# Output projection: first two 512-column blocks computed together from 1024-wide weight loads, with the contraction split into two 64-row halves over four PSUM banks

A Trainium2 kernel in Tile, reviewed for correctness before it was run.

## The reference

~~~python
import jax, jax.numpy as jnp
from jax import lax
import numpy as np
D_MODEL = 2048
BATCH = 1
SEQ = 256
DEPTH = 1
HEAD_DIM = 128
N_HEADS_A = 8
N_HEADS_B = 8
D_A = N_HEADS_A * HEAD_DIM
D_B = N_HEADS_B * HEAD_DIM
D_MIX = D_A + D_B
IDX_HEADS = 16
IDX_DIM = 64
DSA_TOPK_MAX = 256
MOBA_BLOCK = 256
MOBA_TOPK_MAX = 3
DSA_Q_CHUNK = 64
MOBA_Q_CHUNK = 16
RMS_EPS = 1e-6
NEG_INF = -1e30
COL_WIDTHS = [D_A, D_A, D_A, D_A,
              IDX_HEADS * IDX_DIM, IDX_DIM, IDX_HEADS,
              D_B, D_B, D_B, D_B]
D_IN = sum(COL_WIDTHS)
COL_SPLITS = [int(s) for s in np.cumsum(COL_WIDTHS)[:-1]]
kernel_name = "hybrid_dsa_moba_adaln_block"
def _rms_norm(x, g):
    xf = x.astype(jnp.float32)
    y = xf * lax.rsqrt(jnp.mean(xf * xf, axis=-1, keepdims=True) + RMS_EPS)
    return (y * g.astype(jnp.float32)).astype(x.dtype)
def _alibi_slopes(n):
    return jnp.asarray(2.0 ** (-8.0 * np.arange(1, n + 1) / n), dtype=jnp.float32)
def _dsa_attention(q, k, v, q_idx, k_idx, w_idx, slopes):
    B, L, H, Dh = q.shape
    top_k = min(DSA_TOPK_MAX, L // 4)
    n_chunks = L // DSA_Q_CHUNK
    key_pos = jnp.arange(L)
    gather = jax.vmap(lambda t, i: t[i])
    def to_chunks(t):
        return jnp.swapaxes(t.reshape((B, n_chunks, DSA_Q_CHUNK) + t.shape[2:]), 0, 1)
    def chunk_fn(args):
        start, qc, qic, wc = args
        q_pos = start + jnp.arange(DSA_Q_CHUNK)
        logits = jnp.einsum('bqhd,bsd->bqhs', qic, k_idx).astype(jnp.float32) * IDX_DIM ** -0.5
        score = jnp.einsum('bqh,bqhs->bqs', wc.astype(jnp.float32), jax.nn.relu(logits)) * IDX_HEADS ** -0.5
        causal = key_pos[None, :] <= q_pos[:, None]
        score = jnp.where(causal[None], score, NEG_INF)
        _, sel = lax.top_k(score, top_k)
        valid = sel <= q_pos[None, :, None]
        k_sel = gather(k, sel)
        v_sel = gather(v, sel)
        s = jnp.einsum('bqhd,bqkhd->bqhk', qc, k_sel).astype(jnp.float32) * Dh ** -0.5
        dist = (q_pos[None, :, None] - sel).astype(jnp.float32)
        s = s - slopes[None, None, :, None] * dist[:, :, None, :]
        s = jnp.where(valid[:, :, None, :], s, NEG_INF)
        p = jax.nn.softmax(s, axis=-1).astype(v.dtype)
        return jnp.einsum('bqhk,bqkhd->bqhd', p, v_sel)
    starts = jnp.arange(n_chunks) * DSA_Q_CHUNK
    out = lax.map(chunk_fn, (starts, to_chunks(q), to_chunks(q_idx), to_chunks(w_idx)))
    return jnp.swapaxes(out, 0, 1).reshape(B, L, H, Dh)
def _moba_attention(q, k, v, slopes):
    B, L, H, Dh = q.shape
    nb = -(-L // MOBA_BLOCK)
    Lp = nb * MOBA_BLOCK
    pad = ((0, 0), (0, Lp - L), (0, 0), (0, 0))
    kp = jnp.pad(k, pad)
    vp = jnp.pad(v, pad)
    qp = jnp.pad(q, pad)
    scale = Dh ** -0.5
    offs = jnp.arange(MOBA_BLOCK)
    qb = qp.reshape(B, nb, MOBA_BLOCK, H, Dh)
    kb = kp.reshape(B, nb, MOBA_BLOCK, H, Dh)
    vb = vp.reshape(B, nb, MOBA_BLOCK, H, Dh)
    s_self = jnp.einsum('bnqhd,bnshd->bnhqs', qb, kb).astype(jnp.float32) * scale
    rel = offs[:, None] - offs[None, :]
    s_self = s_self - slopes[:, None, None] * rel.astype(jnp.float32)
    s_self = jnp.where(rel >= 0, s_self, NEG_INF)
    lse_self = jax.nn.logsumexp(s_self, axis=-1)
    p_self = jnp.exp(s_self - lse_self[..., None]).astype(v.dtype)
    o_self = jnp.einsum('bnhqs,bnshd->bnqhd', p_self, vb).reshape(B, Lp, H, Dh)[:, :L]
    lse_self = jnp.swapaxes(lse_self, 2, 3).reshape(B, Lp, H)[:, :L]
    top_k = min(MOBA_TOPK_MAX, nb - 1)
    if top_k == 0:
        return o_self.astype(q.dtype)
    k_mean = jnp.mean(kb.astype(jnp.float32), axis=2)
    gate = jnp.einsum('bthd,bnhd->bthn', q.astype(jnp.float32), k_mean)
    q_blk = jnp.arange(L) // MOBA_BLOCK
    past = jnp.arange(nb)[None, :] < q_blk[:, None]
    gate = jnp.where(past[None, :, None, :], gate, NEG_INF)
    _, sel = lax.top_k(gate, top_k)
    k_bh = jnp.transpose(kb, (0, 3, 1, 2, 4))
    v_bh = jnp.transpose(vb, (0, 3, 1, 2, 4))
    bi = jnp.arange(B)[:, None, None, None]
    hi = jnp.arange(H)[None, None, :, None]
    n_chunks = L // MOBA_Q_CHUNK
    def to_chunks(t):
        return jnp.swapaxes(t.reshape((B, n_chunks, MOBA_Q_CHUNK) + t.shape[2:]), 0, 1)
    def chunk_fn(args):
        start, qc, sc = args
        q_pos = start + jnp.arange(MOBA_Q_CHUNK)
        valid = sc < (q_pos // MOBA_BLOCK)[None, :, None, None]
        k_g = k_bh[bi, hi, sc]
        v_g = v_bh[bi, hi, sc]
        s = jnp.einsum('bqhd,bqhjsd->bqhjs', qc, k_g).astype(jnp.float32) * scale
        key_pos = sc[..., None] * MOBA_BLOCK + offs
        dist = (q_pos[None, :, None, None, None] - key_pos).astype(jnp.float32)
        s = s - slopes[None, None, :, None, None] * dist
        s = jnp.where(valid[..., None], s, NEG_INF)
        s = s.reshape(B, MOBA_Q_CHUNK, H, top_k * MOBA_BLOCK)
        lse = jax.nn.logsumexp(s, axis=-1)
        p = jnp.exp(s - lse[..., None]).astype(v.dtype).reshape(B, MOBA_Q_CHUNK, H, top_k, MOBA_BLOCK)
        o = jnp.einsum('bqhjs,bqhjsd->bqhd', p, v_g)
        return o, lse
    starts = jnp.arange(n_chunks) * MOBA_Q_CHUNK
    o_hist, lse_hist = lax.map(chunk_fn, (starts, to_chunks(q), to_chunks(sel)))
    o_hist = jnp.swapaxes(o_hist, 0, 1).reshape(B, L, H, Dh)
    lse_hist = jnp.swapaxes(lse_hist, 0, 1).reshape(B, L, H)
    lse = jnp.logaddexp(lse_self, lse_hist)
    w_self = jnp.exp(lse_self - lse)[..., None]
    w_hist = jnp.exp(lse_hist - lse)[..., None]
    return (o_self * w_self + o_hist * w_hist).astype(q.dtype)
def _hybrid_layer(x, c, w_ada, b_ada, g_norm, w_in, q_norm_a, k_norm_a, k_norm_idx,
                  q_norm_b, k_norm_b, w_out):
    B, L, _ = x.shape
    mod = jax.nn.silu(c) @ w_ada + b_ada
    shift, scale, gate = jnp.split(mod, 3, axis=-1)
    h = _rms_norm(x, g_norm) * (1.0 + scale[:, None, :]) + shift[:, None, :]
    proj = h @ w_in
    qa, ka, va, za, q_idx, k_idx, w_idx, qb, kb, vb, zb = jnp.split(proj, COL_SPLITS, axis=-1)
    heads_a = (B, L, N_HEADS_A, HEAD_DIM)
    heads_b = (B, L, N_HEADS_B, HEAD_DIM)
    qa = _rms_norm(qa.reshape(heads_a), q_norm_a)
    ka = _rms_norm(ka.reshape(heads_a), k_norm_a)
    va = va.reshape(heads_a)
    q_idx = q_idx.reshape(B, L, IDX_HEADS, IDX_DIM)
    k_idx = _rms_norm(k_idx, k_norm_idx)
    qb = _rms_norm(qb.reshape(heads_b), q_norm_b)
    kb = _rms_norm(kb.reshape(heads_b), k_norm_b)
    vb = vb.reshape(heads_b)
    ya = _dsa_attention(qa, ka, va, q_idx, k_idx, w_idx, _alibi_slopes(N_HEADS_A))
    yb = _moba_attention(qb, kb, vb, _alibi_slopes(N_HEADS_B))
    ya = ya.reshape(B, L, D_A) * jax.nn.silu(za)
    yb = yb.reshape(B, L, D_B) * jax.nn.silu(zb)
    y = jnp.concatenate([ya, yb], axis=-1) @ w_out
    return x + gate[:, None, :] * y
def setup_inputs(seed: int = 0) -> dict:
    key = jax.random.key(seed)
    ks = jax.random.split(key, 12)
    nrm = jax.random.normal
    x = nrm(ks[0], (BATCH, SEQ, D_MODEL), jnp.float32)
    c = nrm(ks[1], (BATCH, D_MODEL), jnp.float32)
    w_ada = nrm(ks[2], (DEPTH, D_MODEL, 3 * D_MODEL), jnp.float32) * (0.5 * D_MODEL ** -0.5)
    b_ada = 0.01 * nrm(ks[3], (DEPTH, 3 * D_MODEL), jnp.float32)
    g_norm = 1.0 + 0.02 * nrm(ks[4], (DEPTH, D_MODEL), jnp.float32)
    w_in = nrm(ks[5], (DEPTH, D_MODEL, D_IN), jnp.float32) * D_MODEL ** -0.5
    q_norm_a = 1.0 + 0.02 * nrm(ks[6], (DEPTH, HEAD_DIM), jnp.float32)
    k_norm_a = 1.0 + 0.02 * nrm(ks[7], (DEPTH, HEAD_DIM), jnp.float32)
    k_norm_idx = 1.0 + 0.02 * nrm(ks[8], (DEPTH, IDX_DIM), jnp.float32)
    q_norm_b = 1.0 + 0.02 * nrm(ks[9], (DEPTH, HEAD_DIM), jnp.float32)
    k_norm_b = 1.0 + 0.02 * nrm(ks[10], (DEPTH, HEAD_DIM), jnp.float32)
    w_out = nrm(ks[11], (DEPTH, D_MIX, D_MODEL), jnp.float32) * D_MIX ** -0.5
    return {"x": x, "c": c, "w_ada": w_ada, "b_ada": b_ada, "g_norm": g_norm, "w_in": w_in,
            "q_norm_a": q_norm_a, "k_norm_a": k_norm_a, "k_norm_idx": k_norm_idx,
            "q_norm_b": q_norm_b, "k_norm_b": k_norm_b, "w_out": w_out}
def reference(x, c, w_ada, b_ada, g_norm, w_in, q_norm_a, k_norm_a, k_norm_idx,
              q_norm_b, k_norm_b, w_out):
    for i in range(DEPTH):
        x = _hybrid_layer(x, c, w_ada[i], b_ada[i], g_norm[i], w_in[i], q_norm_a[i], k_norm_a[i],
                          k_norm_idx[i], q_norm_b[i], k_norm_b[i], w_out[i])
    return x
_drawn_inputs = setup_inputs
def setup_inputs(seed=0):
    import zlib
    import numpy as np
    out = dict(_drawn_inputs(seed))
    spreads = {}
    factors = {'b_ada': 7.178,
     'g_norm': 5.366,
     'q_norm_a': 8.0,
     'k_norm_a': 8.0,
     'k_norm_idx': 7.349,
     'q_norm_b': 8.0,
     'k_norm_b': 8.0}
    for name, (base, spread) in spreads.items():
        noise = np.random.default_rng([zlib.crc32(name.encode()), seed]).standard_normal(out[name].shape)
        drawn = base * np.exp(spread * noise) if base else spread * noise
        out[name] = __import__('jax').numpy.asarray(drawn.astype(out[name].dtype))
    for name, factor in factors.items():
        out[name] = (out[name] * factor).astype(out[name].dtype)
    return out
~~~

## The kernel before

This version passed the check below.

~~~python
from contextlib import ExitStack, contextmanager
import concourse.bass as bass
import concourse.tile as tile
from concourse import mybir
from concourse.masks import make_identity
from concourse._compat import with_exitstack
F32 = mybir.dt.float32
F32R = mybir.dt.float32r
AF = mybir.ActivationFunctionType
ALU = mybir.AluOpType
P = 128
L = 256
D = 2048
KT = D // P
DIN = 9296
HD = 128
EPS = 1e-6
BIG = 2.56e32
NEG = -1e30
DONE = -3e38
TOPK = 64
COLS = {
    "i0": (4096, 384), "i1": (4480, 384), "i2": (4864, 336),
    "qa0": (0, 512), "qa1": (512, 512), "ka0": (1024, 512), "ka1": (1536, 512),
    "va0": (2048, 512), "va1": (2560, 512), "za0": (3072, 512), "za1": (3584, 512),
    "qb0": (5200, 512), "qb1": (5712, 512), "kb0": (6224, 512), "kb1": (6736, 512),
    "vb0": (7248, 512), "vb1": (7760, 512), "zb0": (8272, 512), "zb1": (8784, 512),
}
QUADS = ["b0", "b1", "a0", "a1"]
FINAL = ["i2", "i0", "i1"] + [c + q for q in QUADS for c in "zqkv"]
ORDER = ([c + q for q in QUADS[1:] for c in "zqkv"] + ["i2", "i0", "i1"] + [c + QUADS[0] for c in "zqkv"])
EDGES = [0, 1] + list(range(2, KT + 1, 2))
CHUNKS = list(zip(EDGES, EDGES[1:]))
NC = len(CHUNKS)
ADA_AT, ADA_FIRST, ADA_GAP, ADA_LAG, GATE_AT, GATE_GAP = 4, 4, 5.5, 2, 150, 8
NO_WAIT = mybir.DependencyInfo(mybir.DependencyClass.NoSync, mybir.DependencyReason.DATA)
@with_exitstack
def hybrid_block(ctx: ExitStack, tc: tile.TileContext, x, cols, w_ada_t, w_in, w_out, out):
    nc = tc.nc
    consts = ctx.enter_context(tc.tile_pool(name="consts", bufs=1))
    hp = ctx.enter_context(tc.tile_pool(name="hp", bufs=27))
    up = ctx.enter_context(tc.tile_pool(name="up", bufs=37))
    rawp = ctx.enter_context(tc.tile_pool(name="rawp", bufs=4))
    wsp = ctx.enter_context(tc.tile_pool(name="wsp", bufs=4))
    work = ctx.enter_context(tc.tile_pool(name="work", bufs=2))
    psum = ctx.enter_context(tc.tile_pool(name="psum", bufs=1, space=bass.MemoryType.PSUM))
    def u_tile(name, dt=F32, shape=(P, 512)):
        return up.tile(list(shape), dt, tag="u", name=name)
    def h_tile(name, dt=F32):
        return hp.tile([P, L], dt, tag="h", name=name)
    def mm_tile(name):
        return psum.tile([P, 512], F32, tag="mm", bufs=4, name=name)
    def ps_tile(tag, name):
        return psum.tile([P, 512], F32, tag=tag, bufs=1, name=name)
    last_on = {}
    @contextmanager
    def in_order():
        traced = nc.cur_bb.bb.instructions
        n = len(traced)
        yield
        for ins in traced[n:]:
            if ins.engine in last_on:
                tc.add_manual_dep(ins, last_on[ins.engine].name, NO_WAIT, reason="in_order")
            last_on[ins.engine] = ins
    cc = consts.tile([P, 85], F32, name="cc")
    nc.sync.dma_start(cc, cols)
    ident = consts.tile([P, P], F32, name="ident")
    make_identity(nc, ident)
    mhalf = consts.tile([P, 8], F32, name="mhalf")
    nc.vector.memset(mhalf, -0.5)
    dist_i = work.tile([P, 384], mybir.dt.int32, name="dist_i", tag="at", bufs=4)
    nc.gpsimd.iota(dist_i[:, :P], pattern=[[-1, P]], base=0, channel_multiplier=1)
    nc.gpsimd.iota(dist_i[:, P:], pattern=[[-1, L]], base=P, channel_multiplier=1)
    dist = consts.tile([P, 384], F32, name="dist")
    nc.vector.tensor_copy(dist, dist_i)
    sc = consts.tile([P, 384], F32, name="sc")
    nc.gpsimd.memset(sc, 0.0)
    for lo, n, b in ((0, P, 0), (P, L, P)):
        for tl, fill in ((dist, BIG), (sc, NEG)):
            nc.gpsimd.affine_select(out=tl[:, lo:lo + n], in_=tl[:, lo:lo + n], pattern=[[-1, n]],
                                    compare_op=ALU.is_ge, fill=fill, base=b, channel_multiplier=1)
    dista = consts.tile([P, 384], F32, name="dista")
    c_col, bmod, gcol, bgate = cc[:, 0:16], cc[:, 16:48], cc[:, 48:64], cc[:, 69:85]
    kidx_col = cc[:, 68:69]
    s_col = consts.tile([P, 16], F32, name="s_col")
    tnh = consts.tile([P, 16], F32, name="tnh")
    nc.scalar.activation(tnh, c_col, AF.Tanh, scale=0.5)
    nc.vector.scalar_tensor_tensor(s_col, tnh, 1.0, c_col, op0=ALU.add, op1=ALU.mult)
    nc.vector.tensor_scalar(s_col, s_col, 0.5, None, op0=ALU.mult)
    s_row = consts.tile([P, D], F32, name="s_row")
    for n in range(4):
        pt = mm_tile(f"pts{n}")
        for k in range(4):
            nc.tensor.transpose(pt[:, k * P:(k + 1) * P], s_col[:, 4 * n + k:4 * n + k + 1].to_broadcast([P, P]),
                                ident)
        with in_order():
            nc.vector.tensor_copy(s_row[:, n * 512:(n + 1) * 512], pt)
    for k0, k1 in CHUNKS:
        one = bmod[:, k0 + k1:2 * k1]
        nc.gpsimd.tensor_scalar(one, one, 1.0, None, op0=ALU.add)
    gneg = {}
    for i, g in enumerate("ab"):
        gt = consts.tile([P, 1], F32, name=f"gneg{g}")
        nc.vector.scalar_tensor_tensor(gt, cc[:, 64 + 2 * i:65 + 2 * i], -(HD ** -0.5),
                                       cc[:, 65 + 2 * i:66 + 2 * i], op0=ALU.mult, op1=ALU.mult)
        gneg[g] = gt
    def rsqrt(dst, ssq, n):
        nc.gpsimd.tensor_scalar(dst, ssq, 1.0 / n, EPS, op0=ALU.mult, op1=ALU.add)
        nc.gpsimd.tensor_tensor(dst, dst, mhalf[:, :dst.shape[1]], op=ALU.pow)
    w_in_r = w_in.rearrange("(k p) n -> p k n", p=P)
    w_out_r = w_out.rearrange("(k p) n -> p k n", p=P)
    loads = []
    def ada_loads(c):
        ls = [dict(kind="ada", c=c, col=s * KT + k, to=("mod", c, s * (k1 - k0) + k - k0), h=(0, D))
              for k0, k1 in [CHUNKS[c]] for k in range(k0, k1) for s in range(2)]
        ls[-1]["end"] = c
        return ls
    def w_load(src, g, c0, w, kts, kset, first, last, start, final):
        return dict(kind="w", src=src, g=g, c0=c0, w=w, kts=kts, kset=kset, first=first, last=last,
                    start=start, final=final)
    loads += ada_loads(0)
    half = dict(loads[-1])
    loads[-1]["h"], half["h"], half["to"] = (0, D // 2), (D // 2, D), ("mod", 0, "half")
    del loads[-1]["end"]
    loads.append(half)
    ada = [ld for c in range(1, NC) for ld in ada_loads(c)]
    gates = [dict(kind="ada", col=2 * KT + j, to=("gate", j // 4, j % 4), h=(0, D)) for j in range(KT)]
    for n in range(4):
        gates[4 * n + 3]["end"] = NC + n
    known, ready = CHUNKS[0][1], []
    pos = {g: 0 for g in ORDER}
    n_kt, ada_at, gate_at = 0, ADA_AT, GATE_AT
    def between():
        nonlocal ada_at, gate_at
        if ada and n_kt >= ada_at:
            for _ in range(ADA_FIRST if ada_at == ADA_AT else 1):
                ld = ada.pop(0)
                loads.append(ld)
                if "end" in ld:
                    ready.append((n_kt + ADA_LAG, CHUNKS[ld["end"]][1]))
            ada_at += ADA_GAP
        elif gates and n_kt >= gate_at:
            loads.append(gates.pop(0))
            gate_at += GATE_GAP
    turn = list(ORDER)
    while turn:
        while ready and (ready[0][0] <= n_kt or known == pos[turn[0]]):
            known = ready.pop(0)[1]
            if known == KT:
                turn.sort(key=FINAL.index)
        g = turn.pop(0)
        c0, w = COLS[g]
        seg0, end = pos[g], known
        assert end > seg0
        gs = [c + g[1:] for c in "zqkv"]
        if g[0] == "z" and end == seg0 + 1 and [pos[o] for o in gs] == 4 * [seg0]:
            between()
            turn = [o for o in turn if o not in gs]
            members = [w_load(w_in_r, o, COLS[o][0], 512, [seg0], "h", True, True, seg0 == 0, end == KT)
                       for o in gs]
            loads.append(dict(kind="quad", quad=g[1:], k=seg0, members=members))
            n_kt += 4
            for o in gs:
                pos[o] = end
                if end < KT:
                    turn.append(o)
            continue
        for k in range(seg0, end, 4):
            n = min(4, end - k)
            between()
            loads.append(w_load(w_in_r, g, c0, w, list(range(k, k + n)), "h", k == seg0, k + n == end,
                                seg0 == 0, end == KT))
            n_kt += n * w / 512
        pos[g] = end
        if end < KT:
            turn.append(g)
    loads += gates
    yk = {"b0": range(8, 12), "b1": range(12, 16), "a0": range(0, 4), "a1": range(4, 8)}
    seq = [(0, QUADS[:3]), (1, QUADS[:3]), (0, QUADS[3:]), (1, QUADS[3:]), (2, QUADS), (3, QUADS)]
    for n, qs in seq:
        for q in qs:
            loads.append(w_load(w_out_r, f"o{n}", n * 512, 512, list(yk[q]), "y", q == QUADS[0],
                                q == QUADS[-1], True, True))
    n_start = 2 * CHUNKS[0][1] + 1
    loads.insert(n_start - 1, loads.pop(n_start))
    n_issued = 0
    late = []
    def issue(upto):
        nonlocal n_issued
        while n_issued < min(upto, len(loads)):
            ld = loads[n_issued]
            raw = rawp.tile([P, 2048], F32, tag="raw", name=f"raw{n_issued}")
            if ld["kind"] == "ada":
                h0, h1 = ld["h"]
                ld["v"] = raw[:, :h1 - h0]
                nc.sync.dma_start(ld["v"], w_ada_t[ld["col"] * P:(ld["col"] + 1) * P, h0:h1])
                while late:
                    nc.sync.dma_start(*late.pop(0))
            elif ld["kind"] == "quad":
                q, k = ld["quad"], ld["k"]
                base, off = 0 if q[0] == "a" else COLS["qb0"][0], 512 * int(q[1])
                v = raw.rearrange("p (c n) -> p c n", n=512)
                src = w_in[k * P:(k + 1) * P, base:base + 4096].rearrange("p (c n) -> p c n", n=1024)
                first_c = (COLS[ld["members"][0]["g"]][0] - base - off) // 1024
                if n_issued == n_start - 1:
                    nc.sync.dma_start(v[:, first_c:first_c + 1, :], src[:, first_c:first_c + 1, off:off + 512])
                    rest = [(lo, hi) for lo, hi in ((first_c + 1, 4), (0, first_c)) if hi > lo]
                    late.extend((v[:, lo:hi, :], src[:, lo:hi, off:off + 512]) for lo, hi in rest)
                else:
                    nc.sync.dma_start(v, src[:, :, off:off + 512])
                for m in ld["members"]:
                    c = (COLS[m["g"]][0] - base - off) // 1024
                    m["v"] = v[:, c:c + 1, :]
            else:
                kts, w = ld["kts"], ld["w"]
                v = raw[:, :len(kts) * w].rearrange("p (k n) -> p k n", n=w)
                nc.sync.dma_start(v, ld["src"][:, kts[0]:kts[-1] + 1, ld["c0"]:ld["c0"] + w])
                ld["v"] = v
            n_issued += 1
    mod = {}
    def gemv(ld):
        kind, c, i = ld["to"]
        if (kind, c) not in mod:
            mod[kind, c] = work.tile([P, 8], F32, name=f"m{kind}{c}", tag="m" + kind)
        i = 7 if i == "half" else i
        h0, h1 = ld["h"]
        nc.vector.tensor_tensor_reduce(out=ld["v"], in0=ld["v"], in1=s_row[:, h0:h1], scale=1.0, scalar=0.0,
                                       op0=ALU.mult, op1=ALU.add, accum_out=mod[kind, c][:, i:i + 1])
        if "end" in ld:
            ada_done.append(ld["end"])
    ada_done = []
    subs = []
    for li, ld in enumerate(loads):
        for m in ld.get("members", [ld] if ld["kind"] == "w" else []):
            n = len(m["kts"])
            parts = [(o, min(o + 2, n)) for o in range(0, n, 2)]
            for o, e in parts:
                subs.append(dict(li=li, ld=m, o=o, e=e, first=m["first"] and o == 0, last=m["last"] and e == n))
    next_load = 0
    def cast_hi(j):
        nonlocal next_load
        if j >= len(subs):
            return
        sb = subs[j]
        while next_load <= sb["li"]:
            issue(next_load + 4)
            if loads[next_load]["kind"] == "ada":
                gemv_todo.append(loads[next_load])
            next_load += 1
        flush_gemv()
        ld = sb["ld"]
        v = ld["v"][:, sb["o"]:sb["e"], :]
        n, w = v.shape[1], v.shape[2]
        hi = wsp.tile([P, 2, 512], F32R, tag="wh", name=f"wh{j}")
        nc.scalar.activation(hi[:, :n, :w], v, AF.Copy)
        sb["hi"] = hi
    def cast_lo(j):
        if j >= len(subs):
            return
        sb = subs[j]
        v = sb["ld"]["v"][:, sb["o"]:sb["e"], :]
        n, w = v.shape[1], v.shape[2]
        lo = wsp.tile([P, 2, 512], F32R, tag="wl", name=f"wl{j}")
        nc.vector.tensor_tensor(lo[:, :n, :w], v, sb["hi"][:, :n, :w].bitcast(F32), op=ALU.subtract)
        sb["lo"] = lo
    gemv_todo = []
    def flush_gemv():
        while gemv_todo:
            gemv(gemv_todo.pop(0))
    issue(1)
    xt = []
    for t in range(2):
        for j in range(4):
            xx = u_tile(f"x_{t}_{j}")
            nc.sync.dma_start(xx, x[t * P:(t + 1) * P, j * 512:(j + 1) * 512])
            xt.append(xx)
    ssx = consts.tile([P, 8], F32, name="ssx")
    rx = consts.tile([P, 2], F32, name="rx")
    def x_norm(t):
        for j in range(4):
            junk = work.tile([P, 512], F32, name=f"junkx{t}{j}", tag="big", bufs=2)
            with in_order():
                nc.scalar.activation(junk, xt[4 * t + j], AF.Square, accum_out=ssx[:, 4 * t + j:4 * t + j + 1])
        r = rx[:, t:t + 1]
        with in_order():
            nc.vector.tensor_reduce(r, ssx[:, 4 * t:4 * t + 4], axis=mybir.AxisListType.X, op=ALU.add)
            rsqrt(r, r, D)
    def x_scale(j):
        for t in range(2):
            if j == 0 and t == 1:
                nc.gpsimd.tensor_scalar(xt[4 * t + j], xt[4 * t + j], rx[:, t:t + 1], 0.0, op0=ALU.mult, op1=ALU.add)
            else:
                nc.scalar.activation(xt[4 * t + j], xt[4 * t + j], AF.Copy, scale=rx[:, t:t + 1])
    xnT, ptx = {}, {}
    def x_transpose(k2):
        pt = ptx[k2] = ps_tile(("tr", "s", "pt", "pv")[k2 % 4], f"ptx{k2}")
        for t in range(2):
            for i in range(2):
                k = 2 * k2 + i
                nc.tensor.transpose(pt[:, i * L + t * P:i * L + (t + 1) * P],
                                    xt[4 * t + k // 4][:, (k % 4) * P:(k % 4 + 1) * P], ident)
    def x_gain(k):
        xnT[k] = h_tile(f"xnT{k}")
        nc.scalar.activation(xnT[k], ptx[k // 2][:, k % 2 * L:(k % 2 + 1) * L], AF.Copy, scale=gcol[:, k:k + 1])
    hhi, hlo = {}, {}
    def start_mod():
        m = 2 * CHUNKS[0][1] - 1
        ss = mod["mod", 0]
        nc.vector.tensor_tensor(ss[:, :m], ss[:, :m], bmod[:, :m], op=ALU.add)
    def build_h(b):
        k0, k1 = CHUNKS[b]
        n = k1 - k0
        ss = mod["mod", b]
        if b == 0:
            m = 2 * n - 1
            nc.vector.scalar_tensor_tensor(ss[:, m:m + 1], ss[:, 7:8], ss[:, m:m + 1], bmod[:, m:m + 1],
                                           op0=ALU.add, op1=ALU.add)
        else:
            nc.vector.tensor_tensor(ss[:, :2 * n], ss[:, :2 * n], bmod[:, 2 * k0:2 * k1], op=ALU.add)
        for i in range(n):
            k = k0 + i
            sh, am = ss[:, i:i + 1], ss[:, n + i:n + i + 1]
            hhi[k] = h_tile(f"hhi{k}", F32R)
            if b == 0:
                nc.scalar.activation(hhi[k], xnT[k], AF.Identity, bias=sh, scale=am)
                nc.vector.tensor_scalar(xnT[k], xnT[k], am, sh, op0=ALU.mult, op1=ALU.add)
            else:
                nc.scalar.activation(xnT[k], xnT[k], AF.Identity, bias=sh, scale=am)
                nc.scalar.activation(hhi[k], xnT[k], AF.Copy)
            hlo[k] = h_tile(f"hlo{k}", F32R)
            nc.vector.tensor_tensor(hlo[k], xnT[k], hhi[k].bitcast(F32), op=ALU.subtract)
        yield 0
    gate_bc = {}
    def build_gate(n):
        gz = mod["gate", n]
        nc.vector.tensor_tensor(gz[:, :4], gz[:, :4], bgate[:, 4 * n:4 * n + 4], op=ALU.add)
        pm = ps_tile("pv", f"pgate{n}")
        for k in range(4):
            nc.tensor.transpose(pm[:, k * P:(k + 1) * P], gz[:, k:k + 1].to_broadcast([P, P]), ident)
        gate_bc[n] = u_tile(f"gate{n}")
        nc.scalar.activation(gate_bc[n], pm, AF.Copy)
        yield 0
    proj = {}
    quad = {}
    yT = {}
    kiT = consts.tile([P, L], F32, name="kiT")
    w2 = consts.tile([P, 32], F32, name="w2")
    sm = consts.tile([P, 64], F32, name="sm")
    def idx_k():
        for t in range(2):
            src = proj["i2", t]
            junk = work.tile([P, P], F32, name=f"junki{t}", tag="junk")
            nc.scalar.activation(junk[:, :64], src[:, 256:320], AF.Square, accum_out=sm[:, t:t + 1])
            nc.vector.tensor_scalar(w2[:, 16 * t:16 * t + 16], src[:, 320:336], 2.0 ** -5, None, op0=ALU.mult)
        rsqrt(sm[:, 2:4], sm[:, 0:2], 64)
        yield 0
        kk = work.tile([P, 384], F32, name="kk", tag="at", bufs=4)
        for t in range(2):
            for j in range(2):
                nc.scalar.activation(kk[:, t * P + j * 64:t * P + j * 64 + 64], proj["i2", t][:, 256:320],
                                     AF.Copy, scale=sm[:, 2 + t:3 + t])
        yield 0
        pt = ps_tile("pt", "ptk")
        for t in range(2):
            nc.tensor.transpose(pt[:, t * P:(t + 1) * P], kk[:, t * P:(t + 1) * P], ident)
        nc.scalar.activation(kiT, pt[:, :L], AF.Copy, scale=kidx_col)
        yield 0
    def idx_pair(p):
        yield ("need", [f"i{p // 3}"])
        g, c = f"i{p // 3}", (p % 3) * P
        pt = ps_tile("tr", f"ptq{p}")
        for t in range(2):
            nc.tensor.transpose(pt[:, t * P:(t + 1) * P], proj[g, t][:, c:c + P], ident)
        qi = work.tile([P, L], F32, name=f"qi{p}", tag="qi")
        nc.scalar.activation(qi, pt[:, :L], AF.Copy)
        yield 0
        for j in range(2):
            h = 2 * p + j
            ps = ps_tile("s" if j == 0 else "pv", f"lg{h}")
            r0 = 64 * j
            nc.tensor.matmul(ps[:, :P], qi[r0:r0 + 64, :P], kiT[r0:r0 + 64, :P], start=True, stop=True)
            nc.tensor.matmul(ps[:, P:384], qi[r0:r0 + 64, P:], kiT[r0:r0 + 64, :], start=True, stop=True)
            rl = work.tile([P, 384], F32, name=f"rl{h}", tag="at", bufs=4)
            nc.scalar.activation(rl, ps[:, :384], AF.Relu)
            for t, lo, hi in ((0, 0, P), (1, P, 384)):
                nc.vector.scalar_tensor_tensor(sc[:, lo:hi], rl[:, lo:hi], w2[:, 16 * t + h:16 * t + h + 1],
                                               sc[:, lo:hi], op0=ALU.mult, op1=ALU.add)
        yield 0
    def idx_top():
        m8 = work.tile([P, 16], F32, name="m8", tag="m8")
        for r in range(TOPK // 8):
            for t, lo, hi in ((0, 0, P), (1, P, 384)):
                nc.vector.max(m8[:, 8 * t:8 * t + 8], sc[:, lo:hi])
            for t, lo, hi in ((0, 0, P), (1, P, 384)):
                nc.vector.match_replace(out=sc[:, lo:hi], in_to_replace=m8[:, 8 * t:8 * t + 8],
                                        in_values=sc[:, lo:hi], imm_value=DONE)
            yield 0
        nc.vector.tensor_scalar(dista, sc, DONE * 0.5, BIG, op0=ALU.is_ge, op1=ALU.mult)
        nc.vector.tensor_tensor(dista, dista, dist, op=ALU.add)
        yield 0
    def chain(*gs):
        for g in gs:
            yield from g
    def prep(q, c):
        ssq = quad.setdefault((q, c), work.tile([P, 16], F32, name=f"ss{c}{q}", tag="ss", bufs=3))
        for t in range(2):
            for h in range(4):
                junk = work.tile([P, P], F32, name=f"j{c}{q}{t}{h}", tag="junk")
                nc.scalar.activation(junk, proj[c + q, t][:, h * HD:(h + 1) * HD], AF.Square,
                                     accum_out=ssq[:, 4 * t + h:4 * t + h + 1])
        rsqrt(ssq[:, 8:16], ssq[:, 0:8], HD)
        yield 1
        for t in range(2):
            for h in range(4):
                s = proj[c + q, t][:, h * HD:(h + 1) * HD]
                nc.scalar.activation(s, s, AF.Copy, scale=ssq[:, 8 + 4 * t + h:9 + 4 * t + h])
        yield 0
    def prep_z(q):
        for t in range(2):
            z = proj["z" + q, t]
            th = work.tile([P, 512], F32, name=f"th{q}{t}", tag="big", bufs=2)
            nc.scalar.activation(th, z, AF.Tanh, scale=0.5)
            nc.vector.scalar_tensor_tensor(z, th, 1.0, z, op0=ALU.add, op1=ALU.mult)
            yield 0
    def head(q, h):
        hs = slice(h * HD, (h + 1) * HD)
        hid = int(q[1]) * 4 + h
        name = f"{q}{h}"
        pt = ps_tile("tr", "tr" + name)
        for i, c in enumerate("qk"):
            for t in range(2):
                nc.tensor.transpose(pt[:, i * L + t * P:i * L + (t + 1) * P], proj[c + q, t][:, hs], ident)
        qk = work.tile([P, 512], F32, name="qk" + name, tag="qk", bufs=2)
        nc.vector.tensor_copy(qk[:, :L], pt[:, :L])
        nc.scalar.activation(qk[:, L:], pt[:, L:], AF.Copy, scale=gneg[q[0]])
        nb = work.tile([P, 384], F32, name="nb" + name, tag="nb", bufs=2)
        nc.gpsimd.tensor_scalar(nb, dista if q[0] == "a" else dist, 2.0 ** -(hid + 1), 0.0,
                                op0=ALU.mult, op1=ALU.add)
        yield 1
        ps = ps_tile("s", "s" + name)
        nc.tensor.matmul(ps[:, :P], qk[:, :P], qk[:, L:L + P], start=True, stop=True)
        nc.tensor.matmul(ps[:, P:384], qk[:, P:L], qk[:, L:], start=True, stop=True)
        ns = work.tile([P, 384], F32, name="ns" + name, tag="at", bufs=4)
        st = work.tile([P, 8], F32, name="st" + name, tag="st", bufs=4)
        for t, lo, hi in ((0, 0, P), (1, P, 384)):
            nc.vector.tensor_tensor_reduce(out=ns[:, lo:hi], in0=ps[:, lo:hi], in1=nb[:, lo:hi], scale=1.0,
                                           scalar=3e38, op0=ALU.add, op1=ALU.min, accum_out=st[:, t:t + 1])
        for t, lo, hi in ((0, 0, P), (1, P, 384)):
            nc.scalar.activation(ns[:, lo:hi], ns[:, lo:hi], AF.Exp, bias=st[:, t:t + 1], scale=-1.0,
                                 accum_out=st[:, 2 + t:3 + t])
        yield 1
        yield ("need", ["prepz" + q, "v" + q])
        pp = ps_tile("pt", "pt" + name)
        for i in range(3):
            nc.tensor.transpose(pp[:, i * P:(i + 1) * P], ns[:, i * P:(i + 1) * P], ident)
        pT = work.tile([P, 384], F32, name="pT" + name, tag="pT", bufs=2)
        nc.scalar.activation(pT, pp[:, :384], AF.Copy)
        nc.vector.reciprocal(st[:, 4:6], st[:, 2:4])
        for t in range(2):
            z = proj["z" + q, t][:, hs]
            nc.vector.tensor_scalar(z, z, st[:, 4 + t:5 + t], None, op0=ALU.mult)
        yield 1
        pv = ps_tile("pv", "pv" + name)
        nc.tensor.matmul(pv[:, :L], proj["v" + q, 0][:, hs], pT[:, :L], start=True, stop=False,
                         skip_group_check=True)
        nc.tensor.matmul(pv[:, P:L], proj["v" + q, 1][:, hs], pT[:, L:], start=False, stop=True,
                         skip_group_check=True)
        for t in range(2):
            nc.tensor.transpose(pv[:, L + t * P:L + (t + 1) * P], proj["z" + q, t][:, hs], ident)
        yg = work.tile([P, 512], F32, name="yg" + name, tag="yg", bufs=1)
        nc.scalar.activation(yg[:, :L], pv[:, L:], AF.Copy, scale=0.5)
        nc.vector.tensor_tensor(yg[:, L:], pv[:, :L], yg[:, :L], op=ALU.mult)
        k = (0 if q[0] == "a" else 8) + hid
        y = u_tile(f"yT{k}", F32R, (P, 2, L))
        nc.scalar.activation(y[:, 0, :], yg[:, L:], AF.Copy)
        nc.vector.tensor_tensor(y[:, 1, :], yg[:, L:], y[:, 0, :].bitcast(F32), op=ALU.subtract)
        yT[k] = y
        yield 0
    class Bg:
        def __init__(self):
            self.tasks = []
            self.done = set()
            self.now = 0
        def add(self, gen, mark=None, after=()):
            self.tasks.append(dict(gen=gen, mark=mark, at=self.now, need=set(after)))
        def step(self, budget):
            self.now += 1
            for t in list(self.tasks):
                if budget <= 0:
                    break
                if t["at"] > self.now or not t["need"] <= self.done:
                    continue
                if self.advance(t):
                    budget -= 1
        def advance(self, t):
            try:
                r = next(t["gen"])
            except StopIteration:
                self.tasks.remove(t)
                if t["mark"]:
                    self.done.add(t["mark"])
                return False
            if isinstance(r, tuple):
                t["need"] = set(r[1])
                if t["need"] <= self.done:
                    return self.advance(t)
                return True
            t["at"] = self.now + 1 + r
            return True
        def drain(self, mark):
            while mark not in self.done:
                n = len(self.done)
                before = self.now
                self.now += 1
                for t in list(self.tasks):
                    if t["need"] <= self.done:
                        self.advance(t)
                        if mark in self.done:
                            break
                assert self.now - before < 1000
    bg_q = Bg()
    LA = 2
    def start_gemv(i):
        nonlocal next_load
        issue(i + 4)
        with in_order():
            gemv(loads[i])
        next_load = i + 1
    for i in range(n_start - 1):
        start_gemv(i)
        if i == 0:
            x_norm(0)
            x_norm(1)
            with in_order():
                x_scale(0)
                x_transpose(0)
    issue(n_start + 4)
    next_load = n_start
    with in_order():
        cast_hi(0)
        cast_lo(0)
        x_gain(0)
        start_mod()
        x_scale(1)
        for k in range(1, CHUNKS[0][1]):
            x_gain(k)
    start_gemv(n_start)
    with in_order():
        for k2 in range(1, 4):
            x_transpose(k2)
        for _ in build_h(0):
            pass
    ada_done.remove(0)
    with in_order():
        for j in range(1, LA):
            cast_hi(j)
            cast_lo(j)
        for k in range(CHUNKS[0][1], 4):
            x_gain(k)
        x_scale(2)
        x_scale(3)
    acc_ps = {}
    n_heads = 0
    started = set()
    def evac(ld):
        g, w = ld["g"], ld["w"]
        if ld["kset"] == "h":
            for t in range(2):
                ps = acc_ps.pop((g, t))
                if ld["start"]:
                    proj[g, t] = u_tile(f"p_{g}_{t}")
                    nc.scalar.activation(proj[g, t][:, :w], ps[:, :w], AF.Copy)
                else:
                    nc.vector.tensor_tensor(proj[g, t][:, :w], ps[:, :w], proj[g, t][:, :w], op=ALU.add)
        else:
            n = int(g[1])
            for t in range(2):
                ps = acc_ps.pop((g, t))
                o = xr[n, t]
                w = 256 if n == 3 and t == 1 else 512
                for c in range(0, 512, w):
                    tmp = work.tile([P, 512], F32, name=f"o{n}{t}{c}", tag="big", bufs=2)
                    nc.vector.tensor_tensor(tmp[:, :w], ps[:, c:c + w], gate_bc[n][:, c:c + w], op=ALU.mult)
                    nc.vector.tensor_tensor(o[:, c:c + w], tmp[:, :w], o[:, c:c + w], op=ALU.add)
                    nc.sync.dma_start(out[t * P:(t + 1) * P, n * 512 + c:n * 512 + c + w], o[:, c:c + w])
    xr = {}
    pend = []
    since = 99
    def start_heads(gap):
        nonlocal since
        since += 1
        live = len([1 for tk in bg_q.tasks if tk["mark"] and tk["mark"].startswith("hd")])
        if pend and live < 3 and since >= gap:
            q, h = pend[0]
            need = {"prepq" + q, "prepk" + q} | ({"top"} if q[0] == "a" else set())
            if need <= bg_q.done:
                pend.pop(0)
                bg_q.add(head(q, h), f"hd{q}{h}")
                since = 0
    def group_done(g):
        if g[0] == "i":
            bg_q.done.add(g)
        if g == "i2":
            bg_q.add(chain(idx_k(), *[idx_pair(p) for p in (6, 7, 0, 1, 2, 3, 4, 5)], idx_top()), "top")
        if g[0] in "qk" and g[1] in "ab":
            bg_q.add(prep(g[1:], g[0]), "prep" + g)
        if g[0] == "k" and g[1] in "ab":
            pend.extend((g[1:], h) for h in range(4))
        if g[0] == "v":
            bg_q.done.add(g)
        if g[0] == "z":
            bg_q.add(prep_z(g[1:]), "prepz" + g[1:])
    total = len(subs)
    for j in range(total):
        sb = subs[j]
        ld = sb["ld"]
        if 1 <= j <= 4:
            with in_order():
                x_transpose(3 + j)
                for k in range(3 * j + 1, 3 * j + 4):
                    x_gain(k)
        if ld["kset"] == "h":
            for c, (k0, k1) in enumerate(CHUNKS[1:], 1):
                if k0 <= ld["kts"][-1] and k0 not in hhi:
                    bg_q.drain(f"h{c}")
        if ld["kset"] == "y" and "xload" not in started:
            started.add("xload")
            for n in range(4):
                for t in range(2):
                    xr[n, t] = u_tile(f"xr{n}{t}")
                    nc.scalar.dma_start(xr[n, t], x[t * P:(t + 1) * P, n * 512:(n + 1) * 512])
        cast_hi(j + LA)
        cast_lo(j + LA)
        for c in ada_done:
            if c < NC:
                bg_q.add(build_h(c), f"h{c}")
            else:
                bg_q.add(build_gate(c - NC), f"gate{c - NC}")
        ada_done.clear()
        w = ld["w"]
        g = ld["g"]
        if sb["first"]:
            for t in range(2):
                acc_ps[g, t] = mm_tile(f"mm_{ld['kset']}{ld['kts'][0]}_{g}_{t}")
        if ld["kset"] == "y":
            for k in ld["kts"][sb["o"]:sb["e"]]:
                while k not in yT:
                    bg_q.now += 1
                    for tk in list(bg_q.tasks):
                        if tk["need"] <= bg_q.done:
                            bg_q.advance(tk)
                    start_heads(1)
        ks = list(enumerate(ld["kts"][sb["o"]:sb["e"]]))
        order = [(i, k, t) for t in range(2) for i, k in ks] if sb["last"] else [(i, k, t) for i, k in ks for t in range(2)]
        for i, k, t in order:
            ps = acc_ps[g, t][:, :w]
            ts_ = slice(t * P, (t + 1) * P)
            if ld["kset"] == "h":
                a_hi, a_lo = hhi[k][:, ts_], hlo[k][:, ts_]
            else:
                a_hi, a_lo = yT[k][:, 0, ts_], yT[k][:, 1, ts_]
            st = sb["first"] and i == 0
            en = sb["last"] and i == len(ks) - 1
            nc.tensor.matmul(ps, a_hi, sb["hi"][:, i, :w], start=st, stop=False)
            nc.tensor.matmul(ps, a_hi, sb["lo"][:, i, :w], start=False, stop=False)
            nc.tensor.matmul(ps, a_lo, sb["hi"][:, i, :w], start=False, stop=en)
        if sb["last"]:
            if ld["kset"] == "y":
                bg_q.drain(f"gate{ld['g'][1]}")
            evac(ld)
            if ld["kset"] == "h" and ld["final"]:
                group_done(g)
        start_heads(3)
        bg_q.step(9)
    assert not bg_q.tasks and not pend
def kernel(x, c, w_ada, b_ada, g_norm, w_in, q_norm_a, k_norm_a, k_norm_idx, q_norm_b, k_norm_b, w_out):
    import numpy as np
    import concourse.bacc as bacc
    from concourse.bass_utils import run_bass_kernel_spmd
    def col(a):
        return np.asarray(a).reshape(-1, P).T
    b = np.asarray(b_ada).reshape(3, D)
    bmod = np.concatenate([col(b[i])[:, k0:k1] for k0, k1 in CHUNKS for i in range(2)], axis=1)
    ki = np.asarray(k_norm_idx).reshape(64, 1)
    cols = np.ascontiguousarray(np.concatenate(
        [col(c), bmod, col(g_norm), col(q_norm_a), col(k_norm_a), col(q_norm_b),
         col(k_norm_b), np.concatenate([ki, ki], axis=0), col(b[2])], axis=1))
    arrays = {
        "in_x": np.ascontiguousarray(np.asarray(x).reshape(L, D)),
        "in_cols": cols,
        "in_w_ada_t": np.ascontiguousarray(np.asarray(w_ada).reshape(D, 3 * D).T),
        "in_w_in": np.ascontiguousarray(np.asarray(w_in).reshape(D, DIN)),
        "in_w_out": np.ascontiguousarray(np.asarray(w_out).reshape(D, D)),
    }
    nc = bacc.Bacc("TRN2", target_bir_lowering=False, num_devices=1)
    args = [nc.dram_tensor(n, a.shape, mybir.dt.from_np(a.dtype), kind="ExternalInput").ap()
            for n, a in arrays.items()]
    args.append(nc.dram_tensor("out_0", (L, D), F32, kind="ExternalOutput").ap())
    with tile.TileContext(nc) as tc:
        hybrid_block(tc, *args)
    r = run_bass_kernel_spmd(nc, [arrays], core_ids=[0])
    return r.results[0]["out_0"].reshape(1, L, D)
~~~

## The change

The change merges output blocks `o0` and `o1` into one pass over `w_out`, loading two k-tiles by 1024 columns at a time. All four accumulators (two blocks by two token tiles) stay open in the four `mm` banks. Each 128-row contraction is split into rows 0-63 and 64-127, and the two halves are issued alternately to different banks so that the two row groups of the PE array can work side by side. Blocks `o2` and `o3` keep the old path.

~~~diff
--- before.py
+++ after.py
@@ -175,11 +175,14 @@
         if end < KT:
             turn.append(g)
     loads += gates
     yk = {"b0": range(8, 12), "b1": range(12, 16), "a0": range(0, 4), "a1": range(4, 8)}
-    seq = [(0, QUADS[:3]), (1, QUADS[:3]), (0, QUADS[3:]), (1, QUADS[3:]), (2, QUADS), (3, QUADS)]
-    for n, qs in seq:
-        for q in qs:
+    for q in QUADS:
+        for o in (0, 2):
+            loads.append(w_load(w_out_r, "o0", 0, 1024, list(yk[q])[o:o + 2], "y", q == QUADS[0] and o == 0,
+                                q == QUADS[-1] and o == 2, True, True))
+    for n in (2, 3):
+        for q in QUADS:
             loads.append(w_load(w_out_r, f"o{n}", n * 512, 512, list(yk[q]), "y", q == QUADS[0],
                                 q == QUADS[-1], True, True))
     n_start = 2 * CHUNKS[0][1] + 1
     loads.insert(n_start - 1, loads.pop(n_start))
@@ -232,11 +235,17 @@
     subs = []
     for li, ld in enumerate(loads):
         for m in ld.get("members", [ld] if ld["kind"] == "w" else []):
             n = len(m["kts"])
-            parts = [(o, min(o + 2, n)) for o in range(0, n, 2)]
+            step = 1024 // m["w"] if m["w"] > 512 else 2
+            parts = [(o, min(o + step, n)) for o in range(0, n, step)]
             for o, e in parts:
                 subs.append(dict(li=li, ld=m, o=o, e=e, first=m["first"] and o == 0, last=m["last"] and e == n))
+    def cols_of(ld, sb):
+        v = ld["v"][:, sb["o"]:sb["e"], :]
+        if ld["w"] > 512:
+            v = v.rearrange("p k (c n) -> p (k c) n", n=512)
+        return v
     next_load = 0
     def cast_hi(j):
         nonlocal next_load
         if j >= len(subs):
@@ -248,18 +257,18 @@
                 gemv_todo.append(loads[next_load])
             next_load += 1
         flush_gemv()
         ld = sb["ld"]
-        v = ld["v"][:, sb["o"]:sb["e"], :]
+        v = cols_of(ld, sb)
         n, w = v.shape[1], v.shape[2]
         hi = wsp.tile([P, 2, 512], F32R, tag="wh", name=f"wh{j}")
         nc.scalar.activation(hi[:, :n, :w], v, AF.Copy)
         sb["hi"] = hi
     def cast_lo(j):
         if j >= len(subs):
             return
         sb = subs[j]
-        v = sb["ld"]["v"][:, sb["o"]:sb["e"], :]
+        v = cols_of(sb["ld"], sb)
         n, w = v.shape[1], v.shape[2]
         lo = wsp.tile([P, 2, 512], F32R, tag="wl", name=f"wl{j}")
         nc.vector.tensor_tensor(lo[:, :n, :w], v, sb["hi"][:, :n, :w].bitcast(F32), op=ALU.subtract)
         sb["lo"] = lo
@@ -638,9 +647,15 @@
                 bg_q.add(build_gate(c - NC), f"gate{c - NC}")
         ada_done.clear()
         w = ld["w"]
         g = ld["g"]
-        if sb["first"]:
+        pair = [(g, t) for t in range(2)]
+        if w > 512:
+            pair = [(f"o{i}", t) for i in range(2) for t in range(2)]
+        if sb["first"] and w > 512:
+            for o, t in pair:
+                acc_ps[o, t] = mm_tile(f"mm_y{ld['kts'][0]}_{o}_{t}")
+        elif sb["first"]:
             for t in range(2):
                 acc_ps[g, t] = mm_tile(f"mm_{ld['kset']}{ld['kts'][0]}_{g}_{t}")
         if ld["kset"] == "y":
             for k in ld["kts"][sb["o"]:sb["e"]]:
@@ -651,8 +666,22 @@
                             bg_q.advance(tk)
                     start_heads(1)
         ks = list(enumerate(ld["kts"][sb["o"]:sb["e"]]))
         order = [(i, k, t) for t in range(2) for i, k in ks] if sb["last"] else [(i, k, t) for i, k in ks for t in range(2)]
+        if w > 512:
+            k = ks[0][1]
+            for b in range(4):
+                for p in range(3):
+                    for r0 in (0, 64):
+                        b2 = (b + r0 // 32) % 4
+                        o, t = pair[b2]
+                        rs, ts_ = slice(r0, r0 + 64), slice(t * P, (t + 1) * P)
+                        fresh = (r0 == 0) == (b2 < 2)
+                        nc.tensor.matmul(acc_ps[o, t], yT[k][rs, p // 2, ts_],
+                                         sb["lo" if p == 1 else "hi"][rs, int(o[1]), :],
+                                         start=sb["first"] and fresh and p == 0,
+                                         stop=sb["last"] and not fresh and p == 2)
+            order = []
         for i, k, t in order:
             ps = acc_ps[g, t][:, :w]
             ts_ = slice(t * P, (t + 1) * P)
             if ld["kset"] == "h":
@@ -665,10 +694,15 @@
             nc.tensor.matmul(ps, a_hi, sb["lo"][:, i, :w], start=False, stop=False)
             nc.tensor.matmul(ps, a_lo, sb["hi"][:, i, :w], start=False, stop=en)
         if sb["last"]:
             if ld["kset"] == "y":
-                bg_q.drain(f"gate{ld['g'][1]}")
-            evac(ld)
+                for o in ("o0", "o1") if w > 512 else (g,):
+                    bg_q.drain(f"gate{o[1]}")
+            if w > 512:
+                evac(dict(ld, g="o0", w=512))
+                evac(dict(ld, g="o1", w=512))
+            else:
+                evac(ld)
             if ld["kset"] == "h" and ld["final"]:
                 group_done(g)
         start_heads(3)
         bg_q.step(9)
~~~

## The check

The check is the build for the chip, then a run in the instruction-level simulator with its race detector on. The run must end, and the outputs must be finite and agree with the reference within bounds. The ways it can end:

A. it passes
B. a data race: two accesses to the same memory (SBUF, PSUM or DRAM) that nothing orders, a PSUM bank conflict among them
C. a semaphore race: a wait that different increments can meet, or an increment or clear that is not ordered with a wait and can change what the wait sees
D. deadlock or hang: instructions wait on each other for ever, whether the build finds the cycle, the simulator stops, or the run times out
E. NaN or inf turns up in an output or on the way
F. wrong values: finite, but they differ from the reference by more than the check allows
G. a read of memory that was never written or still holds another tile's data, or an access out of bounds
H. the build refuses the kernel: no space, an operand or instruction that the hardware rules do not allow, or a check of the builder such as low-precision accumulation
I. the chip stops the program with an error

## The review, before the run

**Row halves sharing a PSUM bank (highest risk).** The Trainium skill's PSUM page says two row tiles must not write one bank at the same time. With `b2 = (b + r0 // 32) % 4`, the (low, high) bank pairs are:
- b=0: (0,2)
- b=1: (1,3)
- b=2: (2,0)
- b=3: (3,1)

No two neighbouring steps give one bank to opposite halves. Bank 0 moves from low to high across the six matmuls of b=1. The next sub starts at (0,2) after (3,1), which is also clean.

This spacing holds only if the scheduler keeps the order, since no `in_order()` covers this loop.
- A late `lo` stalls p=1 on every bank's own chain. Only the p=0 matmuls of b=1 can move ahead, and that is harmless.
- The weak case is the first sub, where banks 1 and 3 need slots that `va1` still holds. If both were late, b=2 could follow b=0 directly, and bank 2 would go from high to low back to back.
- The final sub of `va1` is ordered t-major, so its t=0 bank is evacuated while t=1 still multiplies. Bank 1 should then be available in time. Its three matmuls have priority over b=2 and restore the gap.
- Bank 3 would have to wait past all of b=2 to do harm.

**Start and stop flags.** `fresh = (r0 == 0) == (b2 < 2)` is true for low rows on banks 0 and 1 (b=0,1) and for high rows on banks 2 and 3 (also b=0,1). Each is that bank's first visit. `start` needs `sb["first"]`, fresh and p=0, so each bank's written-bits are cleared once. `stop` falls on p=2 of the second visit in the last sub. The other matmuls accumulate.

**Operands.** p=0, 1 and 2 give y_hi·w_hi, y_hi·w_lo and y_lo·w_hi, the same three products as before. Both operands use the same `rs`, and `int(o[1])` picks the 512-column half. Starting at partition 64 with 64 rows is already used by `idx_pair`, though in plain fp32. The float32r form is new, but its output still spans all 128 columns.

**Loads and casts.** Two k-tiles by 1024 columns are 2048 floats, exactly one `raw` tile. `step` is 1, so each sub holds one k. `cols_of` turns [P,1,1024] into [P,2,512], which fits `wh` and `wl`. Other widths keep step 2. Loads stay at 16 and subs at 32, so lookahead and ring use are unchanged.

**PSUM slots.** Four `mm` tiles are open against `bufs=4`. The old code also held four while `o0` and `o1` waited for `a1`. First writes follow code order o0t0, o1t0, o0t1, o1t1, which need not match creation order. Heads and gates use `tr`, `s`, `pt` and `pv`, so forcing heads forward cannot need an `mm` slot.

**SBUF slots.** Up to the `xr` loads the `u` allocations are unchanged. With a0 finished, 12 yT, 8 a1 projections, 8 xr and 4 gates make 32. Three a1 heads bring it to 35 of 37. Heads are forced no earlier than before. The gate loads all precede the output loads.

**Evacuation.** Both gates are drained, then `evac(dict(ld, g="o0", w=512))` and its `o1` twin pop exactly the four keys. The vector engine reads a bank only after that bank's final matmul. During b=3 the PE writes banks 3 and 1, while banks 0 and 2 are finished.

**Numerics and uninitialised reads.** Only the summation order changes, after top-k selection. `while k not in yT` still guards every k. All 1024 cast columns are written before use.

**Least trust:** the unpinned order of the row-half matmuls in the first output sub.

A 0.73, B 0.11, C 0.01, D 0.04, E 0.01, F 0.03, G 0.01, H 0.05, I 0.01

Forecast: A

## The result

The version failed with a data race.

~~~text
PsumBankConflict: PSUM bank conflict (core 0): PE WRITE(mm_y8_o1_0_4399) and the earlier PE WRITE(mm_y8_o1_0_4399) both use PSUM bank 0, partitions 0-31, and nothing orders them: the earlier instruction is PE instruction #2096 and engine PE is only synchronized with PE instructions through #2087. PSUM collision: two Tensor Engine matmuls from different row tiles (stationary operands at SBUF partitions 64 and 0, tiling mode 64x128) write the same PSUM bank quadrant (partitions 0-127 and 0-127) without ordering. The PE array runs different row tiles of one tiling mode concurrently; on trn2 this is NRT error 1004 (PSUM_COLLISION) at 4 or more fp32 columns per matmul and silently wrong sums at 1-2 columns. Order the two with a semaphore wait, or put them on different banks. (neuron-cc's scheduler fences such pairs, in a pass concourse does not run; Tile serializes the accesses to each PSUM bank.)
Prior Instruction I-4406 :  PE Matmult out=[dt.float32@mm_y8_o1_0_4399_set:[[512, 128], [1, 512]]] in=[dt.float32r@wh160_4313_set+66048:[[1024, 64], [1, 512]], dt.float32r@yT8_2849_set+33024:[[512, 64], [1, 128]]] start_tensor_calc=False stop_tensor_calc=False tile_size=(64, 128) tile_position=(64, 0) 
Current Instruction I-4413 :  PE Matmult out=[dt.float32@mm_y8_o1_0_4399_set:[[512, 128], [1, 512]]] in=[dt.float32r@wh160_4313_set+512:[[1024, 64], [1, 512]], dt.float32r@yT8_2849_set:[[512, 64], [1, 128]]] start_tensor_calc=False stop_tensor_calc=False tile_size=(64, 128) tile_position=(0, 0) 
~~~

## The repair

A later version passed the same check. Against the failing version:

~~~diff
--- before.py
+++ after.py
@@ -33,6 +33,7 @@
 CHUNKS = list(zip(EDGES, EDGES[1:]))
 NC = len(CHUNKS)
 ADA_AT, ADA_FIRST, ADA_GAP, ADA_LAG, GATE_AT, GATE_GAP = 4, 4, 5.5, 2, 150, 8
+SYNC = mybir.DependencyInfo(mybir.DependencyClass.Sync, mybir.DependencyReason.DATA)
 NO_WAIT = mybir.DependencyInfo(mybir.DependencyClass.NoSync, mybir.DependencyReason.DATA)
 @with_exitstack
 def hybrid_block(ctx: ExitStack, tc: tile.TileContext, x, cols, w_ada_t, w_in, w_out, out):
@@ -569,6 +570,12 @@
         x_scale(2)
         x_scale(3)
     acc_ps = {}
+    last_in = {}
+    last_pe = [None]
+    def queue_pe(ins):
+        if last_pe[0] is not None:
+            tc.add_manual_dep(ins, last_pe[0].name, NO_WAIT, reason="bank")
+        last_pe[0] = ins
     n_heads = 0
     started = set()
     def evac(ld):
@@ -680,6 +687,15 @@
                                          sb["lo" if p == 1 else "hi"][rs, int(o[1]), :],
                                          start=sb["first"] and fresh and p == 0,
                                          stop=sb["last"] and not fresh and p == 2)
+                        ins = nc.cur_bb.bb.instructions[-1]
+                        queue_pe(ins)
+                        if p == 0 and b2 in last_in and last_in[b2][0] != r0:
+                            tc.add_manual_dep(ins, last_in[b2][1].name, SYNC, reason="bank")
+                        if p == 2:
+                            nc.gpsimd.nop()
+                            rel = nc.cur_bb.bb.instructions[-1]
+                            tc.add_manual_dep(rel, ins.name, SYNC, reason="bank")
+                            last_in[b2] = r0, rel
             order = []
         for i, k, t in order:
             ps = acc_ps[g, t][:, :w]
~~~

## Which parts matter

Each of these was run through the same check:

- only the part of the repair at lines 36 to 36 (from `NO_WAIT = mybir.DependencyInfo(mybir.DependencyClass.NoSync, mybir.Dep`) of the failing version: failed with a data race, as before
- only the part of the repair at lines 572 to 572 (from `n_heads = 0`) of the failing version: failed with a data race, as before
- the repair without its part at lines 683 to 683 (from `order = []`) of the failing version: failed with a data race, as before

## Why

**The fault.** The new loop puts two row tiles of the PE array on the same PSUM bank with no wait between them. The lines are `for r0 in (0, 64):`, `b2 = (b + r0 // 32) % 4` and the `nc.tensor.matmul(acc_ps[o, t], yT[k][rs, p // 2, ts_], ...)` call. Rows 0-63 and rows 64-127 both accumulate into each of the four banks. Only their position in the loop separates the two.

**Which trips the message names.** `pair` is `(o0,0), (o0,1), (o1,0), (o1,1)`, so `mm_y8_o1_0` is index 2.
- I-4406 reads `wh160` at 66048 = 64·1024 + 512, which is partition 64, second 512-column half. It reads `yT8` at 33024 = 64·512 + 256, which is partition 64, the lo plane, t=0. That is r0=64, p=2, and index 2 with r0=64 means b=0.
- I-4413 reads `wh160` at 512 and `yT8` at 0. That is r0=0, p=0, and index 2 with r0=0 means b=2.

Each b issues six matmuls. If the numbers follow trace order, I-4401 to I-4406 are b=0, I-4407 to I-4412 are b=1, and I-4413 is the first of b=2. Through b=0 and b=1 each index is visited by one row half only: 0 and 1 low, 2 and 3 high. I-4413 is therefore the first matmul in code order to enter a bank that the other half has written. The check failed at the first opportunity, in the first output sub (k=8).

**Why nothing orders them.** Both writers are PE instructions, and the loop adds no wait. The tool says PE is synchronized with PE only through #2087, while the earlier write is #2096. The six matmuls of b=1 target other banks and carry no ordering for this one.

**The repair.** The cure is in the block placed before `order = []`. After each group's last product (p=2), `nc.gpsimd.nop()` is made to depend on that matmul with `SYNC`. When a bank is next entered from the other half, its p=0 matmul gets a `SYNC` dependency on that nop. This is a PE to Pool to PE chain, so the earlier group has completed before the other half writes. `last_in` outlives the sub, so sub boundaries are covered too. There are 16 subs with 8 visits each: 128 nops, and 124 `SYNC` dependencies of a matmul on a nop, one for every visit but each bank's first. This orders the two writes rather than hiding the message.

`queue_pe` chains all these matmuls in trace order without a wait. That keeps p=1 and p=2 behind the p=0 that carries the wait.

The `SYNC` constant alone failed as before. So did the definitions of `last_in` and `queue_pe` alone. The repair without the block in the loop failed as before. The first two are only support for that block.

**Not settled.** The order chain and the `SYNC` pair sit in one part, so no run tells whether `SYNC` alone would do, or the chain alone. The message does not print the later matmul's place in PE order, so whether b=1 really ran in between is unknown. Whether a direct PE-to-PE `SYNC` edge, without the nop, would satisfy the check is not run.

## On a chip

The Trainium skill's PSUM page states that two TensorE writes from different row tiles of one tiling mode into one bank and quadrant raise error 1004 at four or more fp32 columns, and these write 512, so an actual overlap would do harm. Whether this pair overlaps in time is not shown: if the code's order holds, six matmuls on other banks lie between them, and nothing shown here settles whether that distance keeps the two apart.

## The review in hindsight

The review found the right hazard and the right place, but forecast A with B at 0.11. The step that went wrong is the conclusion drawn from "No two neighbouring steps give one bank to opposite halves. Bank 0 moves from low to high across the six matmuls of b=1." Both sentences are true of the code order, but the review took distance in the instruction stream for an ordering, and then asked only whether the scheduler might shorten that distance.

The review itself cited the rule that two row tiles must not write one bank at the same time. The same page leaves the synchronization between them to software. The next question was which wait separates b=0, r0=64 from b=2, r0=0 on index 2. The loop supplies none: both writers are PE matmuls, the loop contains no other engine's instruction, and no line makes PE wait on its own earlier matmul. That much could be read before any run. That Tile adds no such wait for this pair either is shown by the message, which has PE synchronized with PE only through #2087, although its closing remark says that Tile serializes the accesses to each bank.

The message does not call on the concern about late slots for banks 1 and 3. It names a missing synchronization and does not show a lost gap.

## What to carry to other kernels

When a matmul's contraction is split over row tiles, list for each PSUM bank which row tile writes it and in what order. At every change of row tile within one tiling mode on a bank and quadrant, find the wait or the explicit drain that orders the two. Being on the same engine, or several matmuls apart in the code, did not count as an order in this check. Ask whether each bank can be kept to one row tile. Where a change remains, check that the next tile's first matmul waits on the completion of the previous tile's last one, that no later matmul of its group can be issued ahead of the one that waits, and that the same holds across outer-loop boundaries.
